# A change to a kernel

A Trainium2 kernel in raw Bass for eight cores. Each change is traced through the code before it is run; then its result is given, and at the end why.

## The inputs

From the reference program:

~~~python
D_MODEL = 2048
BATCH = 4
SEQ = 2048
DEPTH = 1
DEC_BATCH = 128
DEC_SEQ = 8
D_MIX = D_MODEL
D_A = (3 * D_MIX) // 8
D_B = (3 * D_MIX) // 8
D_X = D_MIX - D_A - D_B
H_A = 4
HD_A = D_A // H_A
CHUNK_A = 128
H_B = 4
DV_B = D_B // H_B
DK_B = DV_B // 2
D_BK = H_B * DK_B
GATE_RANK = 16
GATE_TAU = 16.0
CHUNK_B = 64
H_X = 4
HD_X = D_X // H_X
N_MEM = 256
EPS = 1e-6
IN_WIDTHS = (D_A, D_A, D_A, D_BK, D_BK, D_B, GATE_RANK, D_B, D_X, D_X)
D_IN = sum(IN_WIDTHS)
def setup_inputs(seed: int = 0) -> dict:
    key = jax.random.key(seed)
    ks = jax.random.split(key, 20)
    f32 = jnp.float32
    nrm = lambda k, s: jax.random.normal(k, s, f32)
    return {
        "x_prompt": nrm(ks[0], (BATCH, SEQ, D_MODEL)),
        "x_sample": nrm(ks[1], (DEC_BATCH, DEC_SEQ, D_MODEL)),
        "mem_prompt": nrm(ks[2], (BATCH, N_MEM, D_MODEL)),
        "state_gla": nrm(ks[3], (DEPTH, DEC_BATCH, H_B, DK_B, DV_B)),
        "cache_mem_k": nrm(ks[4], (DEPTH, DEC_BATCH, N_MEM, H_X, HD_X)),
        "cache_mem_v": nrm(ks[5], (DEPTH, DEC_BATCH, N_MEM, H_X, HD_X)),
        "norm_w": 1.0 + 0.02 * nrm(ks[6], (DEPTH, D_MODEL)),
        "w_in": nrm(ks[7], (DEPTH, D_MODEL, D_IN)) * D_MODEL ** -0.5,
        "a_vnorm_w": 1.0 + 0.02 * nrm(ks[8], (DEPTH, D_A)),
        "a_ws": nrm(ks[9], (DEPTH, H_A, CHUNK_A, CHUNK_A)) * CHUNK_A ** -0.5,
        "a_bs": 0.02 * nrm(ks[10], (DEPTH, H_A, CHUNK_A)),
        "b_wa": nrm(ks[11], (DEPTH, GATE_RANK, D_BK)) * GATE_RANK ** -0.5,
        "b_ba": 0.02 * nrm(ks[12], (DEPTH, D_BK)),
        "b_onorm_w": 1.0 + 0.02 * nrm(ks[13], (DEPTH, DV_B)),
        "mem_norm_w": 1.0 + 0.02 * nrm(ks[14], (DEPTH, D_MODEL)),
        "w_mem_kv": nrm(ks[15], (DEPTH, D_MODEL, 2 * D_X)) * D_MODEL ** -0.5,
        "w_out": nrm(ks[16], (DEPTH, D_MIX, D_MODEL)) * D_MIX ** -0.5,
        "final_norm_w": 1.0 + 0.02 * nrm(ks[17], (D_MODEL,)),
    }
~~~

## The kernel

This version passes the check below. Parts that the changes do not touch are left out, as marked.

~~~python
import numpy as np
from contextlib import ExitStack
import concourse.bass as bass
import concourse.mybir as mybir
from concourse.bass_utils import run_bass_kernel_spmd
F32 = mybir.dt.float32
BF16 = mybir.dt.bfloat16
AF = mybir.ActivationFunctionType
ALU = mybir.AluOpType
AX = mybir.AxisListType
D = 2048
DIN = 5648
EPS = 1e-6
NT = 1152
C_AU, C_AV, C_AG = 0, 768, 1536
# ... lines 16 to 27 stand in the diff
         "bg0": ("in", C_BG, 384, 2, ("kv_mm", "k", 2)), "bg1": ("in", C_BG + 384, 384, 3, ("kv_mm", "v", 0, 1)),
         "x2": ("in", C_XQ + 768, 256, 0, ("kv_mm", "v", 1, 1)), "ag1": ("in", C_AG + 384, 384, 1, ("g_mm", "xg", 1, 2)),
# ... lines 30 to 42 left out
class Book:
# ... lines 44 to 47 left out
    def up(self, name, *key, by=1):
        self.count[name] = self.count.get(name, 0) + by
        assert (name,) + key not in self.noted, (name,) + key
        self.noted[(name,) + key] = self.count[name]
        return by
    def at(self, name, *key):
        return 1 if self.known is None else self.known.noted[(name,) + key]
    def last(self, name):
        return 16 if self.known is None else self.known.count[name]
# ... lines 57 to 62 left out
def program(book):
    nc = bass.Bass("TRN2", target_bir_lowering=False)
    up, at, last = book.up, book.at, book.last
    dr = {}
    def din(name, shape):
        dr[name] = nc.dram_tensor(name, list(shape), F32, kind="ExternalInput").ap()
    def dout(name, shape):
# ... lines 70 to 84 stand in the diff
        place = {"at": base}
        def sb(name, shape, dt):
            n = int(np.prod(shape[1:])) * (4 if dt == F32 else 2)
            t = nc.alloc_sbuf_tensor_at(name, list(shape), dt, offset=place["at"])
            place["at"] += (n + 31) // 32 * 32
            assert place["at"] <= nc.sbuf_usable_end, name
            return t
        def area(start):
            place["at"] = start
        P = [es.enter_context(nc.psum_tensor(f"P{i}", [128, 512], F32)) for i in range(6)]
        T = [es.enter_context(nc.psum_tensor(f"T{i}", [128, 1024], BF16)) for i in range(2)]
# ... lines 96 to 98 left out
        ident = sb("ident", [128, 128], BF16)
# ... lines 100 to 102 left out
        normw = sb("normw_c", [128, 16], F32)
        memw = sb("memw_c", [128, 16], F32)
# ... lines 105 to 108 left out
        rw = sb("rw", [128, 16, 16], BF16)
# ... lines 110 to 115 left out
        nss = sb("nss", [128, 20], F32); nms = sb("nms", [128, 20], F32); nrs = sb("nrs", [128, 20], F32)
        oss = sb("oss", [128, 9, 4], F32); oms = sb("oms", [128, 9, 4], F32); ors = sb("ors", [128, 9, 4], F32)
# ... lines 118 to 127 stand in the diff
        branchT = sb("branchT", [128, 16, NT], BF16)
        W0 = place["at"]
        W = [sb(f"W{i}", [128, 16, 384], BF16) for i in range(4)]
# ... lines 131 to 154 stand in the diff
        ex = {n: [sb(f"{n}{i}", [128, 384], F32) for i in range(2)] for n in ("exg", "ce")}
        area(K0)
        kin = sb("kin", [128, 6, NT], BF16)
        kout = sb("kout", [128, 3, NT], BF16)
# ... lines 159 to 227 left out
        area(H0)
        ysl = [sb(f"ysl{i}", [128, D], F32) for i in range(2)]
        wf_b = sb("wf_b", [128, D], F32)
        scale = 128.0 ** -0.5
# ... lines 232 to 237 stand in the diff
            held = {}
            ring = {"banks": [0, 1, 2, 3, 4, 5], "next": 0}
            def free(b):
                if b in held:
                    name, *key = held.pop(b)
                    pe.wait_ge(S[name], at(name, *key))
            def banks(*bs):
                ring["banks"], ring["next"] = list(bs), 0
            def take(what):
                b = ring["banks"][ring["next"] % len(ring["banks"])]
                ring["next"] += 1
                free(b)
                bank_of[what] = b
                return b
# ... lines 252 to 262 left out
            def tok(b, act_T, t0, w, c0, n, name, *key):
# ... lines 264 to 270 stand in the diff
            def rows_tr(i):
                pe.wait_ge(S["xsb"], at("xsb", i))
                for half in range(2):
                    free(f"T{half}")
                    for k in range(8):
                        src = x_tok[:, i, :] if i < 8 else xsb[i % 2][:] if i < 17 else mxsb[i - 17][:]
                        kk = half * 8 + k
                        ins = pe.transpose(out=T[half][:, k * 128:(k + 1) * 128], in_=src[:, kk * 128:(kk + 1) * 128], identity=ident[:])
                    ins.then_inc(S["xtr"], up("xtr", i, half))
# ... lines 280 to 296 stand in the diff
                for c in range(3):
                    bz = take(("z", g, b, c))
                    pe.matmul(P[bz][:, 0:n], lhsT=bwa[0:17, c * 128:(c + 1) * 128], rhs=rT[0:17, t0:t0 + n], start=True,
                              stop=True).then_inc(S["z_mm"], up("z_mm", g, b, c))
                    held[bz] = ("sp", g, b, c)
            def keys(g, b, c, w):
                t0, n = (PB if g == "p" else TB)[b]
                bk = take(("k", g, b, c))
                feat(bk, 128, preT if g == "p" else hT, t0, n, w, c * 128, "k_mm", g, b, c)
                held[bk] = ("kout", g, b, c)
            def gate(name, c, b):
# ... lines 308 to 312 left out
                held[bg] = ("gu", c, b) if name == "au" else ("sg", name, c, b)
            def fill(items):
                for name, c, b in items:
                    gate(name, c, b)
# ... lines 317 to 366 stand in the diff
            for c, b in main_blocks():
                t0, n = TB[b]
                bq = take(("q", b, c))
# ... lines 370 to 372 left out
            pe.wait_ge(S["Ma"], at("Ma", 14))
            pe.wait_ge(S["Md"], at("Md", 15))
            sA, sB = take("SA"), take("SB")
            for h in range(4):
                for c, r0, rn in PIECES[h]:
                    dst = P[sB][r0:r0 + rn, 0:192] if c == 2 else P[sA][r0:r0 + rn, c * 192:(c + 1) * 192]
# ... lines 379 to 428 left out
            def out_tr(ci):
                free("T0")
                pe.wait_ge(S["ob"], at("ob", ci, 3))
                src = obs if ci == 8 else ob
# ... lines 433 to 447 left out
            for s in range(16):
# ... lines 449 to 458 left out
                for h in range(4):
                    for c, r0, rn in PIECES[h]:
                        dst = P[uB][r0:r0 + rn, 0:192] if c == 2 else P[uA][r0:r0 + rn, c * 192:(c + 1) * 192]
# ... lines 462 to 615 left out
                        mix(8)
# ... lines 617 to 644 stand in the diff
                    if i >= 2:
                        act.wait_ge(S["G"], at("G", *zs[i - 2]))
# ... lines 647 to 660 stand in the diff
            def silu(name, c, b):
                t0, n = TB[b]
                act.wait_ge(S["g_mm"], at("g_mm", name, c, b))
                act.activation(out=branchT[:, GATE_K[name] + c, t0:t0 + n], in_=P[bank_of[name, c, b]][:, 0:n], func=AF.Silu
# ... lines 665 to 668 left out
                        silu(name, c, b)
# ... lines 670 to 695 stand in the diff
            for j, (c, b) in enumerate(main_blocks()):
                t0, n = TB[b]
# ... lines 698 to 704 stand in the diff
            for j, (c, b) in enumerate(main_blocks()):
                t0, n = TB[b]
# ... lines 707 to 709 left out
                else:
                    act.wait_ge(S["kout"], at("kout", "m", *main_blocks()[7 + j][::-1]))
                act.activation(out=ex["exg"][i][:], in_=G[:, c, t0:t0 + n], func=AF.Exp, scale=1.0 / 16).then_inc(S["exq"], up("exq", b, c))
            act.wait_ge(S["exq"], at("exq", 2, 2))
            for half in range(2):
                for j, t in enumerate((8, 0, 1, 2, 3, 4, 5, 6, 7)):
                    act.wait_ge(S["v_mm"], at("v_mm", half, t))
                    act.copy(out=vb[:, t, half * 384:(half + 1) * 384], in_=P[bank_of["v", half, t]][:, 0:384]).then_inc(S["vb"], up("vb", half, t))
                    if half == 1 and j in (4, 6):
                        square(17 + (j - 4) // 2)
            for c in range(4):
                for b in range(3):
                    t0, n = TB[b]
                    act.wait_ge(S["xq_mm"], at("xq_mm", c, b))
                    if c == 0 and b == 0:
                        act.wait_ge(S["xsb"], at("xsb", 18))
                    act.copy(out=qxT[:, c, t0:t0 + n], in_=P[bank_of["xq", c, b]][:, 0:n]).then_inc(S["qx"], up("qx", c, b))
# ... lines 727 to 737 left out
            def o_squares(ci):
                act.wait_ge(S["so_mm" if ci == 8 else "o_mm"], at("so_mm", 15) if ci == 8 else at("o_mm", ci))
                dst = obs if ci == 8 else ob
# ... lines 741 to 816 left out
            for q in (1, 3):
                act.activation(out=ysl[0][:, q * 512:(q + 1) * 512], in_=ysl[0][:, q * 512:(q + 1) * 512], func=AF.Copy,
                               scale=yrs[:, 8:9]).then_inc(S["yss"], up("yss", 9, q))
        def dve_program(dve):
            def features(i):
                if i < 8:
                    dst, t0, w = preT, i * 128, normw
                elif i < 17:
                    dst, t0, w = hT, (i - 8) * 128, normw
                else:
                    dst, t0, w = hmT, (i - 17) * 128, memw
                for half in range(2):
                    dve.wait_ge(S["xtr"], at("xtr", i, half))
# ... lines 830 to 903 stand in the diff
                t0, n = TB[b]
                j = 3 * b + c
                pk = P[bank_of["k", "m", b, c]]
                dve.wait_ge(S["k_mm"], at("k_mm", "m", b, c))
                dve.wait_ge(S["exk"], at("exk", b, c))
                for p in (2 * c, 2 * c + 1):
                    dve.scalar_tensor_tensor(out=kin[:, p, t0:t0 + n], in0=pk[:, 0:n], scalar=pm[:, p:p + 1], in1=ex["exg"][j % 2][:],
                                             op0=ALU.mult, op1=ALU.mult).then_inc(S["kin"], up("kin", b, p))
                dve.wait_ge(S["exe"], at("exe", b, c))
                dve.tensor_tensor(out=kout[:, c, t0:t0 + n], in0=pk[:, 0:n], in1=ex["ce"][j % 2][:], op=ALU.mult).then_inc(S["kout"], up("kout", "m", b, c))
            for c, b in main_blocks():
# ... lines 915 to 918 left out
                dve.scalar_tensor_tensor(out=qin[:, c, t0:t0 + n], in0=P[bank_of["q", b, c]][:, 0:n], scalar=96.0 ** -0.5, in1=ex["exg"][i][:],
                                         op0=ALU.mult, op1=ALU.mult).then_inc(S["qin"], up("qin", b, c))
            dve.wait_ge(S["S_mm"], at("S_mm"))
            dve.tensor_copy(out=Sst[:, 0:2, :].rearrange("p c e -> p (c e)"), in_=P[bank_of["SA"]][:, 0:384]).then_inc(S["Sst"], up("Sst", -1, 0))
            dve.tensor_copy(out=Sst[:, 2, :], in_=P[bank_of["SB"]][:, 0:192]).then_inc(S["Sst"], up("Sst", -1))
# ... lines 924 to 932 left out
            def masked(ci):
                dst, msk = (sTs, maskS) if ci == 8 else (sTb[ci % 2], maskT)
# ... lines 935 to 937 left out
            def o_scale(ci):
                dst = obs if ci == 8 else ob
# ... lines 940 to 943 left out
            def o_gate(ci):
                dve.wait_ge(S["o_tr"], at("o_tr", ci))
                dst = branchT[:, 6:12, ci * 128:(ci + 1) * 128]
# ... lines 947 to 958 left out
            for s in range(16):
# ... lines 960 to 962 left out
                for c in range(3):
                    src = P[bank_of["uB", s]][:, 0:192] if c == 2 else P[bank_of["uA", s]][:, c * 192:(c + 1) * 192]
# ... lines 965 to 968 left out
            def state(ci):
                dve.wait_ge(S["st_mm"], at("st_mm", ci))
                dve.wait_ge(S["Sb"], at("Sb", ci))
                for c in range(3):
                    src = P[bank_of["cB", ci]][:, 0:192] if c == 2 else P[bank_of["cA", ci]][:, c * 192:(c + 1) * 192]
# ... lines 974 to 1037 left out
            def xp_gate(g, h):
                dve.wait_ge(S["xp_pv"], at("xp_pv", g, h))
                dst = branchT[:, 12 + h, g * 512:(g + 1) * 512]
# ... lines 1041 to 1056 left out
            def mixed(t):
                bias = biasS if t == 8 else biasT
                for half in range(2):
                    dve.wait_ge(S["mx_mm"], at("mx_mm", t, half))
                    src = P[bank_of["mx", t, half]][:, 0:384].rearrange("p (c i) -> p c i", c=3)
                    dst = branchT[:, half * 3:half * 3 + 3, t * 128:(t + 1) * 128]
# ... lines 1063 to 1065 left out
            for t in range(9):
                dve.wait_ge(S["vrs"], at("vrs", t))
                for half in range(2):
                    src, w = P[bank_of["av", t, half]][:, 0:384], wv_b[:, half * 384:(half + 1) * 384]
# ... lines 1070 to 1104 left out
            for q in (0, 2):
                dve.wait_ge(S["yn"], at("yn", "w", q))
                dve.tensor_scalar(out=ysl[0][:, q * 512:(q + 1) * 512], in0=ysl[0][:, q * 512:(q + 1) * 512], scalar1=yrs[:, 8:9], scalar2=None,
                                  op0=ALU.mult).then_inc(S["yn"], up("yn", 8, q))
        def pool_program(pool):
            def load(name):
                src, c0, n, slot, before = SLABS[name]
                if before is not None:
                    pool.wait_ge(S[before[0]], at(*before))
                pool.dma_start(out=W[slot][:, :, 0:n], in_=wview[src][:, :, c0:c0 + n]).then_inc(S[f"w{slot}"], up(f"w{slot}", name, by=16))
            def rows(i):
# ... lines 1116 to 1119 left out
                pool.tensor_tensor(out=nrs[:, i:i + 1], in0=nms[:, i:i + 1], in1=mhalf[:, 0:1], op=ALU.pow).then_inc(S["nrs"], up("nrs", i))
                pool.wait_ge(S["nrs"], at("nrs", i))
# ... lines 1122 to 1137 stand in the diff
            pool.memset(resets[:], 1.0).then_inc(S["cst"], up("cst", "resets"))
            pool.wait_ge(S["cst"], at("cst", "resets"))
# ... lines 1140 to 1146 left out
            pool.tensor_copy(out=ident[:], in_=ident_f[:]).then_inc(S["cst"], up("cst", "ident"))
# ... lines 1148 to 1159 left out
                               channel_multiplier=-1).then_inc(S["cst"], up("cst", "blockmask"))
# ... lines 1161 to 1166 stand in the diff
            for name in ("q", "v0", "v1"):
                load(name)
            for c, b in main_blocks():
                t0, n = TB[b]
                j = 3 * b + c
                pool.wait_ge(S["G"], at("G", "m", b, c))
# ... lines 1173 to 1179 stand in the diff
                ins = pool.tensor_tensor(out=dst[:, 0:np_].rearrange("p (m i) -> p m i", m=m),
                                         in0=G[:, c, t0 + 127:t0 + np_:128].unsqueeze(2).broadcast_to([128, m, 128]),
                                         in1=G[:, c, t0:t0 + np_].rearrange("p (m i) -> p m i", m=m), op=ALU.subtract)
# ... lines 1183 to 1306 left out
            for t in range(9):
                pool.wait_ge(S["vss"], at("vss", t, 1))
                pool.tensor_tensor(out=vsum[:, t:t + 1], in0=vss[:, t, 0:1], in1=vss[:, t, 1:2], op=ALU.add).then_inc(S["vsum"], up("vsum", t))
# ... lines 1310 to 1314 left out
            for t in range(9):
                if t < 8:
                    pool.wait_ge(S["yss"], at("yss", t))
                else:
                    pool.wait_ge(S["yss"], at("yss", 8, 2))
                    pool.tensor_tensor(out=yss[:, 8:9], in0=yss[:, 8:9], in1=yss[:, 9:10], op=ALU.add).then_inc(S["yms"], up("yms", 8, 0))
                    pool.wait_ge(S["yms"], at("yms", 8, 0))
                    pool.tensor_tensor(out=yss[:, 8:9], in0=yss[:, 8:9], in1=yss[:, 10:11], op=ALU.add).then_inc(S["yms"], up("yms", 8, 1))
                    pool.wait_ge(S["yms"], at("yms", 8, 1))
                    pool.wait_ge(S["yss"], at("yss", 8, 3))
                    pool.tensor_tensor(out=yss[:, 8:9], in0=yss[:, 8:9], in1=yss[:, 11:12], op=ALU.add).then_inc(S["yms"], up("yms", 8, 2))
                    pool.wait_ge(S["yms"], at("yms", 8, 2))
                pool.tensor_scalar(out=yms[:, t:t + 1], in0=yss[:, t:t + 1], scalar1=1.0 / D, scalar2=EPS, op0=ALU.mult, op1=ALU.add
                                   ).then_inc(S["yms"], up("yms", t))
                pool.wait_ge(S["yms"], at("yms", t))
                pool.tensor_tensor(out=yrs[:, t:t + 1], in0=yms[:, t:t + 1], in1=mhalf[:, 0:1], op=ALU.pow).then_inc(S["yrs"], up("yrs", t))
# ... lines 1331 to 1351 stand in the diff
            sp.wait_ge(S["qin"], at("qin", 2, 2))
            sp.dma_start(out=mxf1[:], in_=dr["mem"][128:256, :]).then_inc(S["mx1"], up("mx1", by=16))
            def load_state(s):
                if s >= 5:
                    sp.wait_ge(S[f"so{s % 5}"], at(f"so{s % 5}", s - 5))
                sp.dma_start(out=S0f[s % 5][:], in_=dr["s0"][s].rearrange("(c p) e -> p c e", c=3)).then_inc(S[f"s0{s % 5}"], up(f"s0{s % 5}", s, by=16))
# ... lines 1358 to 1360 left out
            for j in range(8):
                sp.wait_ge(S["kst"], at("kst", j))
                dst = dr["mkT"][j * 128:(j + 1) * 128, :] if j < 4 else dr["mv"][(j % 2) * 128:(j % 2 + 1) * 128, ((j - 4) // 2) * 256:((j - 4) // 2 + 1) * 256]
                sp.dma_start(out=dst, in_=kst[j][:]).then_inc(S["kvo"], up("kvo", j, by=16))
            for s in range(16):
# ... lines 1366 to 1368 left out
                sp.dma_start(out=dr["ss"][s].rearrange("(c p) e -> p c e", c=3), in_=S0f[s % 5][:]).then_inc(S[f"so{s % 5}"], up(f"so{s % 5}", s, by=16))
            sp.wait_ge(S["Sst"], at("Sst", 7, 2))
            sp.dma_start(out=dr["sp"].rearrange("(c p) e -> p c e", c=3), in_=Sst[:]).then_inc(S["spo"], up("spo", by=16))
# ... lines 1372 to 1376 left out
            for t in range(2):
                src = dr["xp"][t * 128:(t + 1) * 128, :]
# ... lines 1379 to 1383 left out
            for t in range(9):
                if t + 2 < 9:
                    sp.wait_ge(S["yss"], at("yss", t))
                    src = dr["xp"][(t + 2) * 128:(t + 3) * 128, :] if t + 2 < 8 else dr["xs"]
# ... lines 1388 to 1408 left out
def kernel(x_prompt, x_sample, mem_prompt, state_gla, cache_mem_k, cache_mem_v,
# ... lines 1410 to 1419 left out
    wsT = np.ascontiguousarray(a_s.transpose(2, 0, 1))
    wsTs = np.zeros((128, 4, 128), np.float32)
    for s in range(16):
        wsTs[8 * s:8 * s + 8, :, 8 * s:8 * s + 8] = wsT[0:8, :, 0:8]
# ... lines 1424 to 1430 stand in the diff
        "w_mem_kv": f(w_mem_kv).reshape(D, 1024), "w_out": f(w_out).reshape(D, D), "final_norm_w": f(final_norm_w).reshape(1, D),
    }
    zeros_pre = np.zeros((1024, D), np.float32)
# ... lines 1434 to 1469 left out
~~~

## The check

Each version is built for the chip and then run in the instruction-level simulator with its race detector on. The run must end, and the outputs must be finite and agree with the reference within bounds. A version can fail by a data race, a semaphore race, a deadlock, NaN or inf, wrong values, a read of memory that it has not written, or a refusal by the build. The simulator fills memory that was never written with NaN and refuses most reads of bytes that still belong to an earlier tile.

## Change 1, to the kernel above

~~~diff
--- before.py
+++ after.py
@@ -16,12 +16,14 @@
 C_BQ, C_BK, C_BV, C_BR, C_BG = 2304, 2688, 3072, 3840, 3856
 C_XQ = 4624
 TB = [(0, 384), (384, 384), (768, 384)]
-PB = [(0, 512), (512, 512)]
+PB = [(0, 512), (512, 256), (768, 256)]
+PRE_ROWS = (4, 5, 6, 7, 2, 3, 0, 1)
+KP_GROUPS = [((0, 1), (2,)), ((0, 1, 2),), ((0, 1, 2),)]
 PIECES = [[(0, 0, 96)], [(0, 96, 32), (1, 0, 64)], [(1, 64, 64), (2, 96, 32)], [(2, 0, 96)]]
 HEAD = [[(0, 0)], [(1, 0), (2, 1)], [(3, 1), (4, 2)], [(5, 2)]]
 PIECE_ROWS = [(0, 96), (96, 32), (0, 64), (64, 64), (96, 32), (0, 96)]
 KPERM = np.concatenate([np.arange(256), np.arange(288, 384), np.arange(256, 288)])
-SLABS = {"k": ("in", C_BK, 384, 0, None), "q": ("in", C_BQ, 384, 1, ("M_mm", 15)), "v0": ("in", C_BV, 384, 2, ("M_mm", 15)),
+SLABS = {"k": ("k", 0, 384, 0, None), "q": ("in", C_BQ, 384, 1, ("M_mm", 15)), "v0": ("in", C_BV, 384, 2, ("M_mm", 15)),
          "v1": ("in", C_BV + 384, 384, 3, ("M_mm", 15)), "x0": ("in", C_XQ, 384, 0, ("k_mm", "m", 2, 2)),
          "x1": ("in", C_XQ + 384, 384, 1, ("q_mm", 2, 2)), "kv0": ("kv", 0, 384, 2, ("v_mm", 0, 7)),
          "kv1": ("kv", 384, 384, 3, ("v_mm", 1, 7)), "kv2": ("kv", 768, 256, 0, ("xq_mm", 2, 2)),
@@ -70,15 +72,15 @@
         dr[name] = nc.dram_tensor(name, list(shape), F32, kind="ExternalOutput").ap()
     din("xp", [1024, D]); din("xpre", [1024, D]); din("xs", [128, D]); din("mem", [256, D])
     din("s0", [16, 384, 192]); din("ckT", [16, 512, 256]); din("cv", [16, 256, 512])
-    din("normw", [128, 16]); din("memw", [128, 16]); din("w_in", [D, DIN]); din("a_vnorm_w", [1, 768])
+    din("normw", [128, 16]); din("memw", [128, 16]); din("w_in", [D, DIN]); din("w_k", [128, 16, 384]); din("w_r", [128, 16, 16]); din("a_vnorm_w", [1, 768])
     din("wsT", [128, 4, 128]); din("wsTs", [128, 4, 128]); din("biasT", [128, 6, 128]); din("biasS", [128, 6, 128])
     din("bwa", [17, 384]); din("b_onorm_w", [1, 192])
     din("w_mem_kv", [D, 1024]); din("w_out", [D, D]); din("final_norm_w", [1, D])
     dout("yp", [1024, D]); dout("ys", [128, D]); dout("mkT", [512, 256]); dout("mv", [256, 512])
     dout("sp", [384, 192]); dout("ss", [16, 384, 192]); dout("cvs", [128, 768])
-    wview = {"in": dr["w_in"].rearrange("(k p) c -> p k c", p=128), "kv": dr["w_mem_kv"].rearrange("(k p) c -> p k c", p=128)}
+    wview = {"in": dr["w_in"].rearrange("(k p) c -> p k c", p=128), "kv": dr["w_mem_kv"].rearrange("(k p) c -> p k c", p=128), "k": dr["w_k"]}
     wout_v = dr["w_out"].rearrange("(k p) c -> p k c", p=128)
-    TILES = [(dr["xpre"], t) for t in range(8)] + [(dr["xp"], t) for t in range(8)] + [(dr["xs"], 0)]
+    TILES = [(dr["xpre"], t) for t in PRE_ROWS] + [(dr["xp"], t) for t in range(8)] + [(dr["xs"], 0)]
     with ExitStack() as es:
         S = Sems(nc, es)
         base = (nc.sbuf_base + 31) // 32 * 32
@@ -118,10 +120,13 @@
         vss = sb("vss", [128, 9, 2], F32); vsum = sb("vsum", [128, 16], F32); vms = sb("vms", [128, 16], F32); vrs = sb("vrs", [128, 16], F32)
         yss = sb("yss", [128, 12], F32); yms = sb("yms", [128, 16], F32); yrs = sb("yrs", [128, 16], F32)
         amx = sb("amx", [128, 12, 4], F32); anb = sb("anb", [128, 12, 4], F32); asm = sb("asm", [128, 12, 4], F32); ars = sb("ars", [128, 12, 4], F32)
-        gend = sb("gend", [128, 4], F32)
+        gend = sb("gend", [128, 9], F32)
         dec = sb("dec", [128, 3, 24], F32)
         H0 = place["at"]
         ident_f = sb("ident_f", [128, 128], F32)
+        xf_pre = [sb(f"xf{i}", [128, D], F32) for i in range(3, 7)]
+        ex_p = [sb("ex_p2", [128, 512], F32)]
+        assert place["at"] <= H0 + 2 * 16 * NT
         area(H0)
         hT = sb("hT", [128, 16, NT], BF16)
         BR0 = place["at"]
@@ -131,24 +136,24 @@
         K0 = place["at"]
         area(BR0)
         preT = sb("preT", [128, 16, 1024], BF16)
-        ex_p = [sb(f"ex_p{i}", [128, 512], F32) for i in range(2)]
+        ex_p = [sb(f"ex_p{i}", [128, 512], F32) for i in range(2)] + ex_p
         area(BR0)
         M = sb("M", [128, 16, 384], BF16)
         hmT = sb("hmT", [128, 16, 256], BF16)
-        kob_p = sb("kob_p", [128, 8, 384], BF16)
         area(W0 + 12288)
         x_tok = sb("x_tok", [128, 8, D], BF16)
         ws_f = sb("ws_f", [128, 4, 128], F32)
         wss_f = sb("wss_f", [128, 4, 128], F32)
         area(K0)
-        xf = [sb(f"xf{i}", [128, D], F32) for i in range(3)]
+        xf = [sb(f"xf{i}", [128, D], F32) for i in range(3)] + xf_pre
         xsb = [sb(f"xsb{i}", [128, D], BF16) for i in range(2)]
         rT = sb("rT", [17, NT], F32)
         gte = [sb(f"gte{i}", [128, 512], F32) for i in range(2)]
         gtl = [sb(f"gtl{i}", [128, 512], F32) for i in range(2)]
         G0 = place["at"]
         G_p = sb("G_p", [128, 3, 1024], F32)
-        kout_p = sb("kout_p", [128, 3, 1024], BF16)
+        kout_p = sb("kout_p", [128, 3, 512], BF16)
+        kob_p = sb("kob_p", [128, 8, 384], BF16)
         junk = sb("junk", [128, D], BF16)
         area(G0)
         G = sb("G", [128, 3, NT], F32)
@@ -232,6 +237,8 @@
         bank_of = {}
         def main_blocks():
             return [(c, b) for b in range(3) for c in range(3)]
+        def xbuf(i):
+            return i if i < 7 else (i - 7) % 3
         def tile_of(n):
             return n * 128
         def pe_program(pe):
@@ -264,7 +271,8 @@
                 for k in range(16):
                     ins = pe.matmul(P[b][:, 0:n], lhsT=act_T[:, k, t0:t0 + 128], rhs=w[:, k, c0:c0 + n], start=(k == 0), stop=(k == 15))
                 ins.then_inc(S[name], up(name, *key))
-            def warm(b, n):
+            def warm(n):
+                b = ring["banks"][ring["next"] % len(ring["banks"])]
                 free(b)
                 for i in range(n):
                     pe.matmul(P[b][:, 0:512], lhsT=ident[:], rhs=ones_b[:], start=True, stop=True)
@@ -280,17 +288,13 @@
                     held[f"T{half}"] = ("hT", i, half)
             def decay(g, b):
                 t0, n = (PB if g == "p" else TB)[b]
-                hi = 4 * b + 3 if g == "p" else (8 + 3 * b + 2)
+                hi = (3, 5, 7)[b] if g == "p" else (8 + 3 * b + 2)
                 pe.wait_ge(S["hT"], at("hT", hi, 1))
                 br = take(("r", g, b))
                 for k in range(16):
                     ins = pe.matmul(P[br][0:16, 0:n], lhsT=rw[:, k, :], rhs=(preT if g == "p" else hT)[:, k, t0:t0 + n], start=(k == 0), stop=(k == 15))
                 ins.then_inc(S["r_mm"], up("r_mm", g, b))
                 held[br] = ("rT", g, b)
-                if g == "p":
-                    warm((br + 1) % 3, 4)
-                else:
-                    warm((br + 1) % 6, 4 if b == 0 else 8)
             def z(g, b):
                 t0, n = (PB if g == "p" else TB)[b]
                 pe.wait_ge(S["rT"], at("rT", g, b))
@@ -317,50 +321,78 @@
             pe.wait_ge(S["cst"], at("cst", "ident"))
             pe.wait_ge(S["cst"], at("cst", "ones_b"))
             for i in range(4):
-                warm(5, 24 if i == 1 else 8)
+                warm(12)
                 rows_tr(i)
-            warm(5, 6)
+            warm(6)
             pe.wait_ge(S["w_r"], at("w_r"))
             pe.wait_ge(S["cdma"], last("cdma"))
-            banks(0, 1, 2)
+            def kp_tr(b):
+                pe.wait_ge(S["kout"], at("kout", "p", b, 2))
+                t0, n = PB[b]
+                k0 = 256 if b == 2 else 0
+                for j, cs in enumerate(KP_GROUPS[b]):
+                    tb = (j + b) % 2
+                    free(f"T{tb}")
+                    for t in range(n // 128):
+                        for i, c in enumerate(cs):
+                            at0 = (t * len(cs) + i) * 128
+                            ins = pe.transpose(out=T[tb][:, at0:at0 + 128], in_=kout_p[:, c, k0 + t * 128:k0 + (t + 1) * 128], identity=ident[:])
+                    ins.then_inc(S["kp_tr"], up("kp_tr", b, j))
+                    held[f"T{tb}"] = ("kob_p", b, j)
             decay("p", 0)
+            warm(4)
             z("p", 0)
+            warm(8)
             wk = slab("k")
-            banks(3, 4, 5)
-            for c in range(3):
-                keys("p", 0, c, wk)
-                rows_tr(4 + c)
-            rows_tr(7)
-            banks(0, 1, 2)
-            warm(0, 8)
+            keys("p", 0, 0, wk)
+            rows_tr(4)
+            keys("p", 0, 1, wk)
+            rows_tr(5)
+            keys("p", 0, 2, wk)
             decay("p", 1)
+            rows_tr(6)
             z("p", 1)
+            kp_tr(0)
             for c in range(3):
                 keys("p", 1, c, wk)
-            warm(0, 14)
+            rows_tr(7)
+            warm(6)
+            decay("p", 2)
+            warm(4)
+            kp_tr(1)
+            z("p", 2)
+            for c in range(3):
+                keys("p", 2, c, wk)
             rows_tr(8)
-            banks(3, 4, 5, 0, 1, 2)
-            for c in range(3):
-                warm(0, 8)
-                rows_tr(9 + c)
-                free(f"T{c % 2}")
-                pe.wait_ge(S["kout"], at("kout", "p", 1, c))
-                for t in range(8):
-                    ins = pe.transpose(out=T[c % 2][:, t * 128:(t + 1) * 128], in_=kout_p[:, c, t * 128:(t + 1) * 128], identity=ident[:])
-                ins.then_inc(S["kp_tr"], up("kp_tr", c))
-                held[f"T{c % 2}"] = ("kob_p", c)
-            pe.wait_ge(S["kob_p"], at("kob_p", 2))
-            for k in range(16):
-                b = take(("M", k))
-                for t in range(8):
+            def m_part(k, t0, t1):
+                if t0 == 0:
+                    take(("M", k))
+                b = bank_of["M", k]
+                for t in range(t0, t1):
                     ins = pe.matmul(P[b][:, 0:384], lhsT=x_tok[:, t, k * 128:(k + 1) * 128], rhs=kob_p[:, t, :], start=(t == 0), stop=(t == 7))
-                ins.then_inc(S["M_mm"], up("M_mm", k))
-                held[b] = ("Ma" if k % 2 == 0 else "Md", k)
-                if k % 3 == 2:
-                    rows_tr(12 + k // 3)
-            for b in range(3):
-                decay("m", b)
-                z("m", b)
+                if t1 == 8:
+                    ins.then_inc(S["M_mm"], up("M_mm", k))
+                    held[b] = ("Ma" if k % 2 == 0 else "Md", k)
+            pe.wait_ge(S["kob_p"], at("kob_p", 1, 0))
+            for k in range(3):
+                m_part(k, 0, 6)
+            kp_tr(2)
+            rows_tr(9)
+            pe.wait_ge(S["kob_p"], at("kob_p", 2, 0))
+            for k in range(3):
+                m_part(k, 6, 8)
+            for k in range(2, 16):
+                if k > 2:
+                    m_part(k, 0, 8)
+                if k % 2 == 0:
+                    rows_tr(9 + k // 2)
+                if k in (6, 12):
+                    decay("m", k // 6 - 1)
+                if k in (8, 14):
+                    z("m", (k - 2) // 6 - 1)
+            decay("m", 2)
+            warm(8)
+            z("m", 2)
             for c, b in main_blocks():
                 keys("m", b, c, wk)
             w = slab("q")
@@ -617,28 +649,38 @@
         def act_program(act):
             def square(i):
                 if i < 17:
-                    act.wait_ge(S[f"x{i % 3}"], at(f"x{i % 3}", i))
+                    act.wait_ge(S[f"x{xbuf(i)}"], at(f"x{xbuf(i)}", i))
                     if i:
                         act.wait_ge(S["ss"], at("ss", i - 1))
-                    out, src = junk[:], xf[i % 3]
+                    out, src = junk[:], xf[xbuf(i)]
                 else:
                     act.wait_ge(S[f"mx{i - 17}"], at(f"mx{i - 17}"))
                     out, src = mxsb[i - 17][:], (mxf0, mxf1)[i - 17]
                     act.wait_ge(S["exq"], at("exq", 2, 2))
                 act.activation(out=out, in_=src[:], func=AF.Square, accum_out=nss[:, i:i + 1]).then_inc(S["ss"], up("ss", i))
-            zs = [("p", b, c) for b in range(2) for c in range(3)] + [("m", b, c) for b in range(3) for c in range(3)]
+            zs = [("p", b, c) for b in range(3) for c in range(3)] + [("m", b, c) for b in range(3) for c in range(3)]
             def r_copy(g, b):
                 t0, n = (PB if g == "p" else TB)[b]
                 act.wait_ge(S["r_mm"], at("r_mm", g, b))
                 if g == "p" and b == 0:
                     act.wait_ge(S["cst"], at("cst", "rT"))
                 if g == "m":
-                    act.wait_ge(S["z_mm"], at("z_mm", "p", 1, 2))
+                    act.wait_ge(S["z_mm"], at("z_mm", "p", 2, 2))
                 act.copy(out=rT[0:16, t0:t0 + n], in_=P[bank_of["r", g, b]][0:16, 0:n]).then_inc(S["rT"], up("rT", g, b))
             def softplus(g, b):
                 n = (PB if g == "p" else TB)[b][1]
+                def magnitude(c):
+                    i = zs.index((g, b, c))
+                    act.wait_ge(S["z_mm"], at("z_mm", g, b, c))
+                    if i >= 2:
+                        act.wait_ge(S["gtl"], at("gtl", *zs[i - 2]))
+                    act.activation(out=gte[i % 2][:, 0:n], in_=P[bank_of["z", g, b, c]][:, 0:n], func=AF.Abs).then_inc(S["zc"], up("zc", g, b, c))
+                magnitude(0)
+                magnitude(1)
                 for c in range(3):
                     i = zs.index((g, b, c))
+                    if c == 2:
+                        magnitude(2)
                     act.wait_ge(S["zc"], at("zc", g, b, c))
                     act.activation(out=gte[i % 2][:, 0:n], in_=gte[i % 2][:, 0:n], func=AF.Exp, scale=-1.0).then_inc(S["gte"], up("gte", g, b, c))
                     act.wait_ge(S["gte"], at("gte", g, b, c))
@@ -647,14 +689,20 @@
                     act.activation(out=gtl[i % 2][:, 0:n], in_=gte[i % 2][:, 0:n], func=AF.Ln, bias=1.0).then_inc(S["gtl"], up("gtl", g, b, c))
             def prefix_decay(b, c):
                 j = 3 * b + c
-                act.wait_ge(S["gend"], at("gend"))
-                if j >= 2:
-                    act.wait_ge(S["kout"], at("kout", "p", *divmod(j - 2, 3)))
-                act.activation(out=ex_p[j % 2][:], in_=G_p[:, c, b * 512:(b + 1) * 512], func=AF.Exp, scale=-1.0 / 16,
-                               bias=gend[:, c:c + 1]).then_inc(S["ex_p"], up("ex_p", b, c))
-            def kob_prefix(c):
-                act.wait_ge(S["kp_tr"], at("kp_tr", c))
-                act.copy(out=kob_p[:, :, c * 128:(c + 1) * 128], in_=T[c % 2][:].rearrange("p (t d) -> p t d", t=8)).then_inc(S["kob_p"], up("kob_p", c))
+                t0, n = PB[b]
+                act.wait_ge(S["gend"], at("gend", b))
+                if j >= 3:
+                    act.wait_ge(S["kout"], at("kout", "p", *divmod(j - 3, 3)))
+                act.activation(out=ex_p[j % 3][:, 0:n], in_=G_p[:, c, t0:t0 + n], func=AF.Exp, scale=-1.0 / 16,
+                               bias=gend[:, 3 * b + c:3 * b + c + 1]).then_inc(S["ex_p"], up("ex_p", b, c))
+            def kob_prefix(b):
+                t0, n = PB[b]
+                nt = n // 128
+                for j, cs in enumerate(KP_GROUPS[b]):
+                    w = len(cs) * 128
+                    act.wait_ge(S["kp_tr"], at("kp_tr", b, j))
+                    act.copy(out=kob_p[:, t0 // 128:t0 // 128 + nt, cs[0] * 128:cs[0] * 128 + w],
+                             in_=T[(j + b) % 2][:, 0:nt * w].rearrange("p (t d) -> p t d", t=nt)).then_inc(S["kob_p"], up("kob_p", b, j))
             def m_scale(k):
                 act.wait_ge(S["M_mm"], at("M_mm", k))
                 act.activation(out=M[:, k, :], in_=P[bank_of["M", k]][:, 0:384], func=AF.Copy, scale=normw[:, k:k + 1]).then_inc(S["Ma"], up("Ma", k))
@@ -670,26 +718,36 @@
             for i in range(4):
                 square(i)
             r_copy("p", 0)
+            square(4)
             softplus("p", 0)
-            for i in range(4, 8):
-                square(i)
+            for c in range(3):
+                prefix_decay(0, c)
+            square(5)
+            square(6)
             r_copy("p", 1)
+            square(7)
             softplus("p", 1)
-            for b in range(2):
-                for c in range(3):
-                    prefix_decay(b, c)
-            for i in range(8, 11):
-                square(i)
+            kob_prefix(0)
             for c in range(3):
-                square(11 + c)
-                kob_prefix(c)
+                prefix_decay(1, c)
+            square(8)
+            r_copy("p", 2)
+            softplus("p", 2)
+            kob_prefix(1)
+            for c in range(3):
+                prefix_decay(2, c)
+            square(9)
+            kob_prefix(2)
             for k in range(0, 16, 2):
                 m_scale(k)
-                if k in (2, 6, 10):
-                    square(14 + (k - 2) // 4)
-            for b in range(3):
-                r_copy("m", b)
-                softplus("m", b)
+                if k <= 12:
+                    square(10 + k // 2)
+                if k in (6, 12):
+                    r_copy("m", k // 6 - 1)
+                if k in (8, 14):
+                    softplus("m", (k - 2) // 6 - 1)
+            r_copy("m", 2)
+            softplus("m", 2)
             act.wait_ge(S["G"], at("G", "m", 2, 2))
             act.activation(out=dec[:, :, 0:8], in_=G[:, :, 127:1024:128], func=AF.Exp, scale=1.0 / 16).then_inc(S["dec"], up("dec", "p"))
             act.activation(out=dec[:, :, 8:24], in_=G[:, :, 1031:1152:8], func=AF.Exp, scale=1.0 / 16).then_inc(S["dec"], up("dec", "s"))
@@ -698,7 +756,7 @@
                 if j >= 2:
                     act.wait_ge(S["kout"], at("kout", "m", *main_blocks()[j - 2][::-1]))
                 else:
-                    act.wait_ge(S["kob_p"], at("kob_p", 2))
+                    act.wait_ge(S["M_mm"], at("M_mm", 15))
                 act.activation(out=ex["exg"][j % 2][:], in_=G[:, c, t0:t0 + n], func=AF.Exp, scale=-1.0 / 16).then_inc(S["exk"], up("exk", b, c))
                 act.wait_ge(S["ce"], at("ce", b, c))
                 act.activation(out=ex["ce"][j % 2][:], in_=ex["ce"][j % 2][:], func=AF.Exp, scale=1.0 / 16).then_inc(S["exe"], up("exe", b, c))
@@ -830,74 +888,82 @@
                     dve.tensor_tensor(out=dst[:, half * 8:(half + 1) * 8, t0:t0 + 128], in0=T[half][:].rearrange("p (k i) -> p k i", k=8),
                                       in1=w[:, half * 8:(half + 1) * 8].unsqueeze(2).broadcast_to([128, 8, 128]),
                                       op=ALU.mult).then_inc(S["hT"], up("hT", i, half))
-            zs = [("p", b, c) for b in range(2) for c in range(3)] + [("m", b, c) for b in range(3) for c in range(3)]
-            def clamp(g, b, c):
-                n = (PB if g == "p" else TB)[b][1]
-                i = zs.index((g, b, c))
-                dve.wait_ge(S["z_mm"], at("z_mm", g, b, c))
-                if i >= 2:
-                    dve.wait_ge(S["gtl"], at("gtl", *zs[i - 2]))
-                dve.tensor_scalar(out=gte[i % 2][:, 0:n], in0=P[bank_of["z", g, b, c]][:, 0:n], scalar1=-40.0, scalar2=None,
-                                  op0=ALU.max).then_inc(S["zc"], up("zc", g, b, c))
+            zs = [("p", b, c) for b in range(3) for c in range(3)] + [("m", b, c) for b in range(3) for c in range(3)]
             def scan(g, b, c):
                 t0, n = (PB if g == "p" else TB)[b]
                 i = zs.index((g, b, c))
                 dve.wait_ge(S["gtl"], at("gtl", g, b, c))
-                dve.scalar_tensor_tensor(out=gtl[i % 2][:, 0:n], in0=P[bank_of["z", g, b, c]][:, 0:n], scalar=-1.0, in1=gtl[i % 2][:, 0:n],
-                                         op0=ALU.mult, op1=ALU.max).then_inc(S["sp"], up("sp", g, b, c))
+                dve.scalar_tensor_tensor(out=gtl[i % 2][:, 0:n], in0=P[bank_of["z", g, b, c]][:, 0:n], scalar=0.0, in1=gtl[i % 2][:, 0:n],
+                                         op0=ALU.min, op1=ALU.subtract).then_inc(S["sp"], up("sp", g, b, c))
                 dve.wait_ge(S["sp"], at("sp", g, b, c))
                 if g == "p":
-                    if b:
-                        dve.wait_ge(S["G"], at("G", g, 0, c))
                     dve.tensor_tensor_scan(out=G_p[:, c, t0:t0 + n], data0=ones_b[:, 0:n], data1=gtl[i % 2][:, 0:n],
-                                           initial=G_p[:, c, t0 - 1:t0] if b else 0.0, op0=ALU.mult, op1=ALU.subtract).then_inc(S["G"], up("G", g, b, c))
+                                           initial=0.0, op0=ALU.mult, op1=ALU.add).then_inc(S["G"], up("G", g, b, c))
                 else:
+                    if b == 0 and c == 0:
+                        dve.wait_ge(S["kp_tr"], last("kp_tr"))
                     dve.tensor_tensor_scan(out=G[:, c, t0:t0 + n], data0=resets[:, 1 if b == 2 else 0, :], data1=gtl[i % 2][:, 0:n],
-                                           initial=0.0, op0=ALU.mult, op1=ALU.subtract).then_inc(S["G"], up("G", g, b, c))
+                                           initial=0.0, op0=ALU.mult, op1=ALU.add).then_inc(S["G"], up("G", g, b, c))
             def gates(g, b):
-                clamp(g, b, 0)
-                clamp(g, b, 1)
-                scan(g, b, 0)
-                clamp(g, b, 2)
-                scan(g, b, 1)
-                scan(g, b, 2)
+                for c in range(3):
+                    scan(g, b, c)
+                if g == "p":
+                    t1 = PB[b][0] + PB[b][1] - 1
+                    dve.wait_ge(S["G"], at("G", "p", b, 2))
+                    if b == 0:
+                        dve.tensor_scalar(out=gend[:, 0:3], in0=G_p[:, :, t1], scalar1=1.0 / 16, scalar2=None, op0=ALU.mult).then_inc(S["gend"], up("gend", b))
+                    else:
+                        dve.wait_ge(S["gend"], at("gend", b - 1))
+                        dve.scalar_tensor_tensor(out=gend[:, 3 * b:3 * b + 3], in0=G_p[:, :, t1], scalar=1.0 / 16, in1=gend[:, 3 * b - 3:3 * b],
+                                                 op0=ALU.mult, op1=ALU.add).then_inc(S["gend"], up("gend", b))
             def prefix_key(b, c):
                 j = 3 * b + c
+                n = PB[b][1]
+                k0 = 256 if b == 2 else 0
                 dve.wait_ge(S["k_mm"], at("k_mm", "p", b, c))
                 dve.wait_ge(S["ex_p"], at("ex_p", b, c))
-                dve.tensor_tensor(out=kout_p[:, c, b * 512:(b + 1) * 512], in0=P[bank_of["k", "p", b, c]][:], in1=ex_p[j % 2][:],
+                if b:
+                    dve.wait_ge(S["kp_tr"], at("kp_tr", 0, 1))
+                dve.tensor_tensor(out=kout_p[:, c, k0:k0 + n], in0=P[bank_of["k", "p", b, c]][:, 0:n], in1=ex_p[j % 3][:, 0:n],
                                   op=ALU.mult).then_inc(S["kout"], up("kout", "p", b, c))
             dve.memset(pm[:], 0.0).then_inc(S["pm"], up("pm", "zero"))
             dve.wait_ge(S["pm"], at("pm", "zero"))
             for p, (r0, rn) in enumerate(PIECE_ROWS):
                 dve.memset(pm[r0:r0 + rn, p:p + 1], 1.0).then_inc(S["pm"], up("pm", p))
-            dve.wait_ge(S["cdma"], last("cdma"))
+            dve.wait_ge(S["nw"], last("nw"))
+            for i in range(4):
+                features(i)
+            gates("p", 0)
+            features(4)
+            features(5)
+            for c in range(3):
+                prefix_key(0, c)
+            features(6)
+            gates("p", 1)
+            features(7)
+            for c in range(3):
+                prefix_key(1, c)
+            gates("p", 2)
+            for c in range(3):
+                prefix_key(2, c)
+            features(8)
+            dve.wait_ge(S["ws"], last("ws"))
             dve.wait_ge(S["cst"], at("cst", "maskT"))
             dve.tensor_tensor(out=WT[:], in0=ws_f[:], in1=maskT[:].unsqueeze(1).broadcast_to([128, 4, 128]), op=ALU.mult).then_inc(S["WT"], up("WT", 0))
             dve.tensor_tensor(out=WTs[:], in0=wss_f[:], in1=maskT[:].unsqueeze(1).broadcast_to([128, 4, 128]), op=ALU.mult).then_inc(S["WT"], up("WT", 1))
-            for i in range(4):
-                features(i)
-            gates("p", 0)
-            for i in range(4, 8):
-                features(i)
-            gates("p", 1)
-            dve.wait_ge(S["G"], at("G", "p", 1, 2))
-            dve.tensor_scalar(out=gend[:, 0:3], in0=G_p[:, :, 1023], scalar1=1.0 / 16, scalar2=None, op0=ALU.mult).then_inc(S["gend"], up("gend"))
-            for b in range(2):
-                for c in range(3):
-                    prefix_key(b, c)
-            for i in range(8, 12):
-                features(i)
+            features(9)
             def m_scale(k):
                 dve.wait_ge(S["M_mm"], at("M_mm", k))
                 dve.tensor_scalar(out=M[:, k, :], in0=P[bank_of["M", k]][:, 0:384], scalar1=normw[:, k:k + 1], scalar2=None,
                                   op0=ALU.mult).then_inc(S["Md"], up("Md", k))
             for k in range(1, 16, 2):
                 m_scale(k)
-                if k in (1, 5, 7, 11, 13):
-                    features({1: 12, 5: 13, 7: 14, 11: 15, 13: 16}[k])
-            gates("m", 0)
-            gates("m", 1)
+                if k == 7:
+                    gates("m", 0)
+                if k == 13:
+                    gates("m", 1)
+                if k <= 13:
+                    features(10 + (k - 1) // 2)
             gates("m", 2)
             dve.wait_ge(S["pm"], last("pm"))
             for c, b in main_blocks():
@@ -1122,16 +1188,15 @@
                 if 10 <= i < 17:
                     pool.wait_ge(S["xtr"], at("xtr", i - 2, 1))
                 if i < 8:
-                    dst, src = x_tok[:, i, :], xf[i % 3]
+                    dst, src = x_tok[:, i, :], xf[xbuf(i)]
                 elif i < 17:
-                    dst, src = xsb[i % 2][:], xf[i % 3]
+                    dst, src = xsb[i % 2][:], xf[xbuf(i)]
                 else:
                     dst, src = mxsb[i - 17][:], (mxf0, mxf1)[i - 17]
                 pool.tensor_scalar(out=dst, in0=src[:], scalar1=nrs[:, i:i + 1], scalar2=1.0, op0=ALU.mult, op1=ALU.mult
                                    ).then_inc(S["xsb"], up("xsb", i))
             pool.memset(ones_f[:], 1.0).then_inc(S["cst"], up("cst", "ones_f"))
-            pool.dma_start(out=rw[:], in_=wview["in"][:, :, C_BR:C_BR + 16]).then_inc(S["w_r"], up("w_r", by=16))
-            load("k")
+            pool.dma_start(out=rw[:], in_=dr["w_r"]).then_inc(S["w_r"], up("w_r", by=16))
             pool.memset(ones_b[:], 1.0).then_inc(S["cst"], up("cst", "ones_b"))
             pool.memset(mhalf[:], -0.5).then_inc(S["cst"], up("cst", "mhalf"))
             pool.memset(rT[:], 1.0).then_inc(S["cst"], up("cst", "rT"))
@@ -1161,6 +1226,9 @@
             for i in range(8):
                 if i == 0:
                     pool.wait_ge(S["cst"], at("cst", "mhalf"))
+                if i == 3:
+                    pool.wait_ge(S["x3"], at("x3", 3))
+                    load("k")
                 rows(i)
             for i in range(8, 17):
                 rows(i)
@@ -1173,7 +1241,7 @@
                 if j >= 2:
                     pool.wait_ge(S["kout"], at("kout", "m", *main_blocks()[j - 2][::-1]))
                 else:
-                    pool.wait_ge(S["kp_tr"], at("kp_tr", 2))
+                    pool.wait_ge(S["M_mm"], at("M_mm", 15))
                 dst = ex["ce"][j % 2]
                 np_ = 384 if b < 2 else 256
                 m = np_ // 128
@@ -1331,21 +1399,21 @@
         def sp_program(sp):
             def load_rows(i):
                 src, t = TILES[i]
-                if i >= 3:
-                    sp.wait_ge(S["xsb"], at("xsb", i - 3))
-                if i == 4:
-                    sp.wait_ge(S["w0"], at("w0", "k"))
-                sp.dma_start(out=xf[i % 3][:], in_=src[t * 128:(t + 1) * 128, :]).then_inc(S[f"x{i % 3}"], up(f"x{i % 3}", i, by=16))
+                j = xbuf(i)
+                if i >= 7:
+                    sp.wait_ge(S["xsb"], at("xsb", i - 7 if i < 10 else i - 3))
+                sp.dma_start(out=xf[j][:], in_=src[t * 128:(t + 1) * 128, :]).then_inc(S[f"x{j}"], up(f"x{j}", i, by=16))
             load_rows(0)
+            sp.dma_start(out=normw[:], in_=dr["normw"]).then_inc(S["nw"], up("nw", by=16))
             load_rows(1)
-            sp.dma_start(out=normw[:], in_=dr["normw"]).then_inc(S["cdma"], up("cdma", "normw", by=16))
-            load_rows(2)
             sp.dma_start(out=memw[:], in_=dr["memw"]).then_inc(S["cdma"], up("cdma", "memw", by=16))
             sp.dma_start(out=wo_b[:], in_=dr["b_onorm_w"].partition_broadcast(128)).then_inc(S["cdma"], up("cdma", "wo", by=16))
             sp.dma_start(out=bwa[:], in_=dr["bwa"]).then_inc(S["cdma"], up("cdma", "bwa", by=16))
-            sp.dma_start(out=ws_f[:], in_=dr["wsT"]).then_inc(S["cdma"], up("cdma", "ws", by=16))
-            sp.dma_start(out=wss_f[:], in_=dr["wsTs"]).then_inc(S["cdma"], up("cdma", "wss", by=16))
-            for i in range(3, 17):
+            for i in range(2, 8):
+                load_rows(i)
+            sp.dma_start(out=ws_f[:], in_=dr["wsT"]).then_inc(S["ws"], up("ws", "t", by=16))
+            sp.dma_start(out=wss_f[:], in_=dr["wsTs"]).then_inc(S["ws"], up("ws", "s", by=16))
+            for i in range(8, 17):
                 load_rows(i)
             sp.wait_ge(S["G"], at("G", "m", 2, 2))
             sp.dma_start(out=mxf0[:], in_=dr["mem"][0:128, :]).then_inc(S["mx0"], up("mx0", by=16))
@@ -1424,7 +1492,8 @@
     heads = (np.arange(768) // 192).reshape(6, 128).T
     shared = {
         "normw": np.ascontiguousarray(f(norm_w).reshape(16, 128).T), "memw": np.ascontiguousarray(f(mem_norm_w).reshape(16, 128).T),
-        "w_in": w, "a_vnorm_w": f(a_vnorm_w).reshape(1, 768), "wsT": wsT, "wsTs": wsTs,
+        "w_in": w, "w_k": np.ascontiguousarray(w[:, C_BK:C_BK + 384].reshape(16, 128, 384).transpose(1, 0, 2)),
+        "w_r": np.ascontiguousarray(w[:, C_BR:C_BR + 16].reshape(16, 128, 16).transpose(1, 0, 2)), "a_vnorm_w": f(a_vnorm_w).reshape(1, 768), "wsT": wsT, "wsTs": wsTs,
         "biasT": np.ascontiguousarray(a_b[heads]), "biasS": np.ascontiguousarray(np.tile(a_b[:, 0:8], (1, 16))[heads]),
         "bwa": np.ascontiguousarray(np.concatenate([f(b_wa).reshape(16, 384), f(b_ba).reshape(1, 384)])[:, KPERM]),
         "b_onorm_w": f(b_onorm_w).reshape(1, 192),
~~~

### Trace

1. Hunks in order.
- Constants: `PB` has 3 blocks, `PRE_ROWS` reorders prefix tiles, `KP_GROUPS` is new, and slab "k" reads `w_k`.
- Inputs: `w_k` and `w_r` are added.
- SBUF: `gend` is 9 wide. `xf3..6` and `ex_p2` sit at H0. `kob_p` moves behind a halved `kout_p`, so `junk` moves too.
- PE: `warm(n)` picks the next ring bank. `kp_tr` and `m_part` are new, and the order is interleaved.
- ACT: Abs replaces the DVE clamp. Prefix decay and the `kob_p` copy go per block.
- DVE: log-sigmoid form, per-block `gend`, and WT built later.
- Pool: "k" loads at i==3, and the `ce` wait changes.
- SP: 7 x buffers, with new semaphores `nw` and `ws`.
- Host: two repacked weights.

2. H0 space. `ident_f` 512 + 4·8192 + 2048 = 35328, and the assert allows 2·16·1152 = 36864. These bytes alias `hT`, first written by `features(8)`. Could that overwrite a live `xf3..6`? It waits `xtr(8)`. PE issued that after `xsb(8)`, and the cumulative count covers pool's reads of rows 3..6, which themselves follow `ss`, hence ACT's squares. `ex_p2` is last read by `prefix_key(2, 2)`, in its first 256 columns, which `features(8)` does not write. `ident_f` was consumed before PE's `ident` wait.

3. G0 area. `G_p` 0–12288, `kout_p` to 15360, `kob_p` to 21504, `junk` to 25600. Later `G` is 0–13824, `exg` reaches 16896 and `ce` 19968. Does `G` hit live `G_p` or `kout_p`? The first main scan has `dve.wait_ge(S["kp_tr"], last("kp_tr"))`. That is count 4, the block 2 transpose, which follows every `kout`, hence every `ex_p` read of `G_p`. `exg1`, `ce0` and `ce1` cover `kob_p`, whose last readers are the M matmuls; both writers now wait `M_mm` 15. The end grows by 3072 bytes; constants and later areas are not printed, so no total can be formed.

4. x buffers. `xbuf`: 0..6 direct, 7→0, 8→1, 9→2, 10→0, 16→0. `load_rows(7)` waits `xsb(0)`, 9 waits `xsb(2)`, 10 waits `xsb(7)`, 16 waits `xsb(13)`: each time the previous tenant. Each `x0` increment follows the `square` that waited on the prior value, so one semaphore does not mix two in-flight loads.

5. Removed DVE `cdma` wait. It covered `normw`, `memw`, `wo_b`, `ws_f` and `wss_f`. `normw` now has `nw`, waited before `features(0)`; ACT's `m_scale` inherits it through `hT` and `M_mm`. `memw` and `wo_b` are used after PE results, and PE waited `last("cdma")`. `ws` is waited before WT. The `maskT` wait moved later too, so is `ones_b` ready for the prefix scans? PE waited `cst ones_b` before the transposes DVE waits on. `resets` is set before `ident` in pool order, which PE also waited.

6. WT later. `ws_f` and `wss_f` fill W0+45056 to 49152, inside W3, which "v1" overwrites. That load waits `M_mm` 15. PE reached it after `rows_tr(10)` freed T on `hT(9)`, and `features(9)` follows WT on DVE.

7. Gate arithmetic. ACT gives |z|, then exp(−|z|), then ln(1+·). DVE computes min(z,0) − ln, which is log sigmoid, and the scan adds it. Abs for i waits `gtl` of i−2; Ln waits `G` of i−2. The z bank is released on `sp`, which follows both the ACT and DVE reads.

8. Block order. Rows 4–7 come first, then 2–3, then 0–1, each with a fresh scan. `gend(1)` = own end/16 + `gend(0)`, which is the right suffix decay. Exponents are at most zero. `x_tok` and `kob_p` share the processed tile order, so M's sum is unchanged.

9. Transposes. Block 0: T0 holds 4·2·128 = 1024 columns, T1 holds 512. Blocks 1 and 2 hold 768 in T1 and T0. ACT reads `T[(j + b) % 2]` with matching widths, into tiles 0–3, 4–5 and 6–7. `kout_p` columns are 0:512, 0:256 and 256:512; blocks 1 and 2 wait `kp_tr(0, 1)` before overwriting.

10. PSUM ring.
- r p0 takes 0, z 1–3, k 4,5,0; r p1 1, z 2–4, k 5,0,1; r p2 2, z 3–5, k 0–2. M0–2 take 3–5.
- Each take pops the earlier holder: bank 4 for z(p,1,2) waits `kout(p,0,0)`, for instance.
- M0–2 stay open across `kp_tr(2)` and `rows_tr(9)`. Each owns a whole bank and the intervening transposes use T banks, so the Trainium skill's rule that `first_mm` clears its whole bank does not reach them.
- `warm` frees its bank first and is overwritten by a starting matmul.

11. Deadlock, early part.
- `rows_tr(5)` needs `square(5)`, after `prefix_decay(0)`, which needs `gend(0)`; DVE's `gates("p", 0)` needs only z p0, already issued.
- z p1's third bank needs `kout(p,0,0)`; DVE issues it after `features(5)`.
- `rows_tr(7)` needs `kob_p(0,0)`, after softplus p1, which needs DVE `gates("p", 1)`, and that precedes `features(7)`.
- `kp_tr(1)` needs `prefix_decay(1)`, issued before softplus p2, so z p2 may follow it.

12. Deadlock, middle and end.
- `rows_tr(9)` needs `kob_p(2,0)` and `square(9)`, both before ACT's `m_scale(0)`.
- At k=6, `decay("m", 0)` needs `hT(10)`, done after `m_scale(1)`. At k=8, z m0 needs `r_copy`, after ACT's `m_scale(6)`.
- DVE blocks in `gates("m", 0)` after `m_scale(7)`. ACT reaches softplus m0 after `m_scale(8)` and `square(14)`; PE issued M8 and z m0 without needing `hT(13)`.
- At k=14, `rows_tr(16)` needs `features(15)`, ahead of `gates("m", 1)`. M15's bank 2 waits only `rT(m,1)`.
No cycle appears.

13. M over preT: bytes 0–12288 of BR0. `m_scale` waits `M_mm`, and matmuls complete in order after `keys("p", 2, ...)`. `rT` rewriting for m waits `z_mm(p,2,2)`.

14. Weights. `w_k` reshape(16,128,384).transpose(1,0,2) equals the old "(k p) c" view. Both casts stay on the gpsimd queue, which the Trainium skill requires for casting DMAs.

15. Weighing. No fault is found. The riskiest access is `features(8)` writing `hT` over `xf3..6` and `ex_p2`, closed by `xtr(8)` behind `xsb(8)` and, for the read in `prefix_key(2, 2)`, by disjoint bytes. What remains is the unprinted space total and any hidden user of the renamed keys. The forecast is a pass.

Verdict before the run: it passes the check (chance of passing: 80 in 100).

### Result

The version passed the check. It also gave the right result on a Trainium2 chip.

## Why change 1 passed

A near version deadlocked:

~~~text
DeadlockException: Deadlock detected!
simulate(): machine quiescent with 5 timeline(s) still parked — deadlock:
  Core 0: ACT waits for DVE, DVE waits for PE, PE waits for PL, PL waits for ACT.
  Core 0: ACT is stuck at I-5441 (EventSemaphore, just before kernel.py:694): kout (Sem112) is 0 and must be >= 1. DVE I-6211 (TensorTensor, kernel.py:925) would add 1, but comes 6 instructions after I-6205, where DVE is stuck; 17 more instructions would add to it.
[cut]
~~~

From that version to this one:

~~~diff
--- before.py
+++ after.py
@@ -126,4 +126,6 @@
         ident_f = sb("ident_f", [128, 128], F32)
         xf_pre = [sb(f"xf{i}", [128, D], F32) for i in range(3, 7)]
+        ex_p = [sb("ex_p2", [128, 512], F32)]
+        assert place["at"] <= H0 + 2 * 16 * NT
         area(H0)
         hT = sb("hT", [128, 16, NT], BF16)
@@ -135,5 +137,5 @@
         area(BR0)
         preT = sb("preT", [128, 16, 1024], BF16)
-        ex_p = [sb(f"ex_p{i}", [128, 512], F32) for i in range(2)]
+        ex_p = [sb(f"ex_p{i}", [128, 512], F32) for i in range(2)] + ex_p
         area(BR0)
         M = sb("M", [128, 16, 384], BF16)
@@ -690,7 +692,7 @@
                 t0, n = PB[b]
                 act.wait_ge(S["gend"], at("gend", b))
-                if j >= 2:
-                    act.wait_ge(S["kout"], at("kout", "p", *divmod(j - 2, 3)))
-                act.activation(out=ex_p[j % 2][:, 0:n], in_=G_p[:, c, t0:t0 + n], func=AF.Exp, scale=-1.0 / 16,
+                if j >= 3:
+                    act.wait_ge(S["kout"], at("kout", "p", *divmod(j - 3, 3)))
+                act.activation(out=ex_p[j % 3][:, 0:n], in_=G_p[:, c, t0:t0 + n], func=AF.Exp, scale=-1.0 / 16,
                                bias=gend[:, 3 * b + c:3 * b + c + 1]).then_inc(S["ex_p"], up("ex_p", b, c))
             def kob_prefix(b):
@@ -923,5 +925,5 @@
                 if b:
                     dve.wait_ge(S["kp_tr"], at("kp_tr", 0, 1))
-                dve.tensor_tensor(out=kout_p[:, c, k0:k0 + n], in0=P[bank_of["k", "p", b, c]][:, 0:n], in1=ex_p[j % 2][:, 0:n],
+                dve.tensor_tensor(out=kout_p[:, c, k0:k0 + n], in0=P[bank_of["k", "p", b, c]][:, 0:n], in1=ex_p[j % 3][:, 0:n],
                                   op=ALU.mult).then_inc(S["kout"], up("kout", "p", b, c))
             dve.memset(pm[:], 0.0).then_inc(S["pm"], up("pm", "zero"))
~~~

The place closest to breaking is ACT's order `softplus("p", 0)`, `prefix_decay(0, c)` for three c, then `square(5)`. DVE runs `features(4)`, `features(5)` and only then `prefix_key(0, c)`.

With two `ex_p` buffers, `prefix_decay(0, 2)` has j = 2 and waits for `kout` ("p", 0, 0), count 1. That is the reported wait: `kout` is 0 and must be >= 1. The increment is the first `prefix_key`, behind `features(5)` on DVE. I-6205 to I-6211 counts as two wait-and-multiply pairs, two waits and the product, so DVE likely sits at the first `xtr` wait of `features(5)`. PE needs `xsb` of row 5 for that, Pool needs `ss` of row 5, and ACT gives it only in `square(5)`, behind its own wait. This is the printed ring ACT, DVE, PE, PL, ACT.

Here `if j >= 3:` and `ex_p[j % 3]` give block 0 three slots and no `kout` wait. The first reuse, `prefix_decay(1, 0)`, waits for `kout` ("p", 0, 0) after squares 5 to 7 are issued, so the ring cannot close there. The rule comes from the code and the message: an in-order engine must not wait on work that needs its own later instruction.

The trace in hindsight. Step 11 decided it, with step 12: it placed `square(5)` "after `prefix_decay(0)`, which needs `gend(0)`" and found no cycle. It did not name the `ex_p` slot wait, which j = 0, 1 and 2 skip and whose absence keeps that order free. Step 15 instead ranked `hT` over `xf3..6` and `ex_p2` first; step 2's closure of that overlap through `xsb(8)` holds for `xf3..6`.

The recounts of 35328 against 36864, 25600, the four `kp_tr` increments and bank 2 for M15 agree with the code.

Steps 3 and 15 left the space total open because allocations are left out; the build's success settles it, and the run settles the doubt about renamed keys. The result on the chip is a separate run.

To carry over. When a per-block producer on an in-order engine is moved ahead of work that its consumer's engine must finish first, count its buffers against the trips before that work, and follow each slot-reuse wait back to the producer's own later instructions.
